# A change to a kernel

A Trainium2 kernel in Tile. Each change is traced through the code before it is run; then its result is given, and at the end why.

## The inputs

From the reference program:

~~~python
D_MODEL = 1024
BATCH = 1
SEQ = 256
DEPTH = 2
N_A = DEPTH // 2
N_B = DEPTH - N_A
CONV_WIDTH = 31
N_HEADS = 8
HEAD_DIM = 64
V_DIM = 2 * HEAD_DIM
QK_WIDTH = 2 * N_HEADS * HEAD_DIM
V_WIDTH = N_HEADS * V_DIM
N_BUCKETS = 32
MAX_DISTANCE = 128
Q_BLOCK = 128
N_EXPERTS = 16
N_GROUPS = 4
EXPERTS_PER_GROUP = N_EXPERTS // N_GROUPS
TOP_K = 2
D_EXPERT = 512
ALPHA = (2.0 * DEPTH) ** 0.25
BETA = (8.0 * DEPTH) ** -0.25
LN_EPS = 1e-5
DEPTH_2 = 1
ATTN_HEADS = 8
ATTN_KV_GROUPS = 2
IDX_HEADS = 4
IDX_DIM = 64
TOPK_MAX = 256
NUM_BUCKETS = 32
HGRN_HEADS = 4
HGRN_DIM = 128
HGRN_CHUNK = 64
CONV_W = 512
CONV_K = 3
D_FF = 4 * D_MODEL
ATTN_W = ATTN_HEADS * HEAD_DIM
KV_W = ATTN_KV_GROUPS * HEAD_DIM
HGRN_W = HGRN_HEADS * HGRN_DIM
N_BRANCH = 3
EPS = 1e-6
SPLITS = (ATTN_W, KV_W, KV_W,
          IDX_HEADS * IDX_DIM, IDX_DIM, IDX_HEADS,
          HGRN_W, HGRN_W, HGRN_W, HGRN_W,
          CONV_W, CONV_W, CONV_W,
          N_BRANCH * D_MODEL)
def setup_inputs(seed=0):
    out = dict(first_inputs(seed))
    for name, value in second_inputs(seed + 1).items():
        if name != "x":
            out[name + "_2"] = value
    return out
def setup_inputs(seed=0):
    import zlib
    import numpy as np
    out = dict(_drawn_inputs(seed))
    spreads = {}
    factors = {'b_subln_g': 2.743,
     'q_norm_g_2': 8.0,
     'k_norm_g_2': 8.0,
     'hgrn_norm_g_2': 8.0,
     'ln_mlp_g_2': 3.355}
    for name, (base, spread) in spreads.items():
        noise = np.random.default_rng([zlib.crc32(name.encode()), seed]).standard_normal(out[name].shape)
        drawn = base * np.exp(spread * noise) if base else spread * noise
        out[name] = __import__('jax').numpy.asarray(drawn.astype(out[name].dtype))
    for name, factor in factors.items():
        out[name] = (out[name] * factor).astype(out[name].dtype)
    return out
~~~

## The kernel

This version passes the check below. Parts that the changes do not touch are left out, as marked.

~~~python
import math
from contextlib import ExitStack, contextmanager
import numpy as np
import concourse.bass as bass
import concourse.tile as tile
from concourse import mybir
from concourse._compat import with_exitstack
from concourse.bass import ds
from concourse.masks import make_identity
F32 = mybir.dt.float32
F32R = mybir.dt.float32r
BF16 = mybir.dt.bfloat16
# ... lines 13 to 16 left out
PSUM = bass.MemoryType.PSUM
P = 128
T = 256
D = 1024
KD = D // P
# ... lines 22 to 27 left out
CW = 31
# ... lines 29 to 41 left out
TQ, TB = 4, 8
class Weights:
    def __init__(self, kernel, srcs, depth):
        self.kernel, self.srcs, self.depth = kernel, srcs, depth
        self.loaded, self.parts, self.splits = [], [], 0
    def load(self):
        cols = self.srcs[len(self.loaded)]
        k, m = cols[0].shape[0] // P, sum(c.shape[1] for c in cols)
        u, o = self.kernel.unit([k, m], kind="R"), 0
        for c in cols:
            self.kernel.nc.sync.dma_start(u[:, :, o:o + c.shape[1]], c.rearrange("(k p) n -> p k n", p=P))
            o += c.shape[1]
        self.loaded.append(u)
    def split(self):
# ... lines 56 to 58 left out
        k, m = u.shape[1] // 2, u.shape[2]
        src = u[:, half * k:half * k + k]
        t = self.kernel.unit([2, k, m], F32R, kind="W")
        late = self.kernel.tc.keep_in_program_order if self.splits < 2 or 4 <= self.splits < 6 else lambda i: i
        late(nc.scalar.copy(t[:, 0], src))
        late((nc.gpsimd if self.splits == 2 or self.splits % 4 == 3 else nc.vector).tensor_sub(t[:, 1], src, t[:, 0].bitcast(F32)))
        if half == 0:
            self.parts.append([])
# ... lines 67 to 73 left out
class Kernel:
    def __init__(self, ctx, tc, a, dbg=None):
        self.tc, self.nc, self.a = tc, tc.nc, a
        self.dbg = dbg or {}
        self.consts = ctx.enter_context(tc.tile_pool(name="consts", bufs=1))
        self.dram = ctx.enter_context(tc.tile_pool(name="dram", bufs=1, space=bass.MemoryType.DRAM))
        self.early, self.rings, self.units = {}, [], FIRST
        self.fresh()
    def fresh(self):
        self.x = [[self.consts.tile([P, 512], F32, name="x", tag="x", bufs=4) for _ in range(2)] for _ in range(2)]
# ... lines 84 to 91 left out
    def weights(self, bufs):
        with self.tc.tile_pool(name=f"ring{bufs}", bufs=bufs, side="right", reuse_waits="tile") as ring:
            self.rings = self.rings + [ring] * bufs
            yield
    @contextmanager
    def phase(self, name):
        with self.tc.tile_pool(name=name, bufs=1, reuse_waits="tile") as c, \
                self.tc.tile_pool(name=name + "_ps", bufs=1, space=PSUM, reuse_waits="tile") as self.ps:
            yield c
    def bank(self, shape=(P, 512), name="b", dt=F32, tag="b", bufs=8):
        return self.ps.tile(list(shape), dt, name=name, tag=tag, bufs=bufs)
    def unit(self, shape, dt=F32, kind=""):
# ... lines 104 to 109 left out
        return ring.tile([P] + list(shape), dt, name="w", tag="w")
    def rows(self, src, kind=""):
        k, n = src.shape[0] // P, src.shape[1]
        assert k * n <= UNIT
        t = self.unit([k, n], kind=kind)
        self.nc.sync.dma_start(t, src.rearrange("(k p) n -> p k n", p=P))
        return t
    def setup(self):
        nc, c, a = self.nc, self.consts, self.a
        self.ones = self.layers.tile([P, P], BF16, name="ones")
        nc.vector.memset(self.ones, 1.0)
        nc.scalar.activation(self.c.tile([P, 1], F32, name="table"), self.ones[:, :1], AF.Sigmoid)
        first = c.tile([P, P + NPC], F32, name="first")
        self.wdw = self.c.tile([P, KD * 32 + 32], F32, name="wdw")
        self.load_x(0)
        nc.scalar.dma_start(first, a["first"])
        self.load_x(1)
        self.ident, self.pc = first[:, :P], first[:, P:P + NPC]
        self.second = second = c.tile([P, SECOND], F32, name="second")
        self.caus, o = second[:, :P], P
        self.iota, o = second[:, o:o + CAP], o + CAP
        self.desc, o = second[:, o:o + 4], o + 4
        self.before, o = second[:, o:o + 16], o + 16
        self.halves, o = second[:, o:o + 2], o + 2
        self.rw, o = second[:, o:o + KD * NE].rearrange("p (k e) -> p k e", e=NE), o + KD * NE
        self.rb, o = second[:, o:o + NE], o + NE
        self.rwg = self.layers.tile([P, 2, KD, NE], F32, name="rwg")
        self.rsc = self.layers.tile([P, 2, 2, NE], F32, name="rsc")
        self.aff = c.tile([P, 2, NE], F32, name="aff")
        self.alpha = self.layers.tile([P, P], F32, name="alpha")
        nc.gpsimd.tensor_scalar(self.alpha, self.ident, ALPHA, None, op0=OP.mult)
        self.upper = self.layers.tile([P, P], BF16, name="upper")
        nc.gpsimd.affine_select(out=self.upper, in_=self.ones, compare_op=OP.is_gt, fill=0.0, base=0,
                                pattern=[[1, P]], channel_multiplier=-1)
    def load_x(self, t):
        for h in range(2):
            self.nc.sync.dma_start(self.x[t][h], self.a["x"][0, t * P:(t + 1) * P, h * 512:h * 512 + 512])
    def warm(self, n, b):
        for _ in range(n):
            self.tc.keep_in_program_order(
                self.nc.tensor.matmul(b.rearrange("p (i n) -> p i n", i=4), self.ones,
                                      self.ones[:, None, :].to_broadcast([P, 4, P]), start=True, stop=True))
    def distance_rows(self):
        nc = self.nc
        tb, r = (self.consts.tile(s, F32, name=n, tag="x", bufs=4) for s, n in (([33, 400], "tables"), ([16, 384], "rows")))
        nc.sync.dma_start(tb, self.a["tables"])
        b = self.bank(name="db", tag="cvb", bufs=2)
        nc.tensor.matmul(b[:16, :384], tb[:, :16], tb[:, 16:], start=True, stop=True)
        nc.vector.tensor_copy(r, b[:16, :384])
        return r
    def tables(self, rows):
# ... lines 161 to 168 stand in the diff
        lb, lr = tmp[:, :24].rearrange("p (i h) -> p i h", h=4), tmp[:, 24:28]
        ll = tmp[:, 32:160].rearrange("p (a d) -> p a d", d=64)
        nc.vector.tensor_mul(ll, lp[:, :, 0], lp[:, :, 1])
        nc.vector.tensor_reduce(lr[:, 0:2], ll, axis=AX.X, op=OP.add)
        nc.scalar.activation(lr[:, 2:4], lr[:, 0:2], AF.Exp)
        self.nlam = nlam = self.consts.tile([P, 1], F32, name="nlam")
        nc.vector.tensor_sub(nlam, lr[:, 3:4], lr[:, 2:3])
        nc.vector.tensor_scalar(nlam, nlam, -LAM0, None, op0=OP.add)
        self.lb = self.consts.tile([P, 2, 4], F32, name="lb2")
        self.gain2 = self.consts.tile([P, 2, KD], F32, name="gain2")
        for i, n in enumerate(("ln_ffn_g", "ln_ffn_b")):
            nc.vector.tensor_mul(self.gain2[:, i], self.param(n, KD, KD), self.param("ln_mix_g_2", 0, KD))
        low, one, lna, ln1, gap = lb[:, 2], lb[:, 3], lb[:, 4], self.lb[:, 0], self.lb[:, 1]
        raw = self.param("hgrn_lb_2", 0, 4)
        nc.vector.tensor_sub(lb[:, 0], raw, raw)
        nc.scalar.activation(lb[:, 0], lb[:, 0], AF.Exp)
        nc.vector.reciprocal(lb[:, 1], lb[:, 0])
        nc.vector.tensor_mul(lb[:, 1], lb[:, 0], lb[:, 1])
        nc.vector.tensor_sub(low, lb[:, 1], lb[:, 1])
        nc.vector.tensor_scalar(one, low, -1.0, 1.0, op0=OP.mult, op1=OP.add)
        nc.scalar.activation(ln1, one, AF.Ln)
        nc.vector.tensor_scalar(lb[:, 5], low, 1e-19, None, op0=OP.max)
        nc.scalar.activation(lna, lb[:, 5], AF.Ln)
        nc.vector.tensor_scalar(lb[:, 5], low, 0.0, NEG, op0=OP.is_le, op1=OP.mult)
        nc.vector.tensor_add(lna, lna, lb[:, 5])
        nc.vector.tensor_sub(gap, lna, ln1)
    def router(self, onesm):
        nc, c = self.nc, self.c
        g, b = (self.param(n, 0, 16).rearrange("p (l k) -> p l k", l=2)[:, :, :, None].to_broadcast([P, 2, KD, NE])
                for n in ("ln_mix_g", "ln_mix_b"))
        rw = self.rw[:, None].to_broadcast([P, 2, KD, NE])
        t = c.tile([P, 2, KD, NE], F32, name="rwb", tag="sg", bufs=2)
        r = c.tile([P, 2, 2, NE], F32, name="rsum", tag="sg", bufs=2)
        nc.gpsimd.tensor_mul(self.rwg, rw, g)
        nc.gpsimd.tensor_mul(t, rw, b)
        for i, v in enumerate((self.rwg, t)):
            nc.vector.tensor_reduce(r[:, :, i], v.rearrange("p l k e -> p l e k"), axis=AX.X, op=OP.add)
        o = self.bank((P, 4 * NE), name="rsb", tag="cvb", bufs=2)
        nc.tensor.matmul(o, onesm, r.rearrange("p l i e -> p (l i e)"), start=True, stop=True)
        nc.scalar.mul(self.rsc, o.rearrange("p (l i e) -> p l i e", l=2, i=2), float(D))
    def route_half(self, t, h, yT, banks):
        b = banks((P, 4, P))
# ... lines 211 to 221 left out
    def bcast_rows(self, v, n=P):
        return bass.AP(tensor=v.tensor, offset=v.offset, ap=[[0, n]] + [list(x) for x in v.ap])
# ... lines 224 to 266 left out
    def parts(self, y, src):
        self.nc.scalar.copy(y[:, 0], src)
        self.nc.vector.tensor_sub(y[:, 1], src, y[:, 0].bitcast(F32))
    def proj(self, shape=(P, 512)):
        return self.bank(shape, name="pr", tag="pr", bufs=4)
    def work(self, shape=(P, 512)):
        return self.bank(shape, name="wk", tag="wk", bufs=4)
# ... lines 274 to 277 left out
    def rsqrt_steps(self, pool, out, v, eps, n, scale=1.0, sub=None, tags=None):
        nc = self.nc
        n, bufs = ([n], 2) if isinstance(n, int) else (list(n), 1)
# ... lines 281 to 289 left out
        if sub is None:
            yield nc.vector.tensor_scalar(half, v, 0.5 * scale, 0.5 * eps, op0=OP.mult, op1=OP.add)
        else:
            yield nc.vector.scalar_tensor_tensor(half, v, eps, sub, op0=OP.add, op1=OP.subtract)
            yield nc.vector.tensor_scalar(half, half, 0.5, None, op0=OP.mult)
        yield nc.vector.tensor_scalar(i[:, 0], half.bitcast(I32), 1, None, op0=OP.arith_shift_right)
        yield nc.vector.tensor_scalar(neg, half, -1.0, None, op0=OP.mult)
        yield nc.vector.tensor_scalar(i[:, 1], i[:, 0], -1.0, float(0x5EF75A86), op0=OP.mult, op1=OP.add)
        for k in range(3):
            if n == [1]:
                yield nc.vector.scalar_tensor_tensor(q, y, y, neg, op0=OP.mult, op1=OP.mult)
            else:
                yield nc.vector.tensor_mul(q, y, y)
                yield nc.vector.tensor_mul(q, q, neg)
            dst = out if k == 2 else s[3]
            yield nc.vector.scalar_tensor_tensor(dst, q, 1.5, y, op0=OP.add, op1=OP.mult)
# ... lines 306 to 309 left out
    def moments(self, pool, src):
        nc, n, out = self.nc, len(src[0]), []
        for _ in src:
            out.append([pool.tile(s, F32, name=name, tag=name + str(n), bufs=2)
                        for name, s in (("st", [P, n, 6]), ("mv", [P, 2]), ("lrs", [P, 1]))])
        def stats(h0=0, h1=n):
            for h in range(h0, h1):
                for (st, _, _), v in zip(out, src):
                    nc.vector.bn_stats(st[:, h], v[h])
# ... lines 319 to 323 left out
        return [(mv[:, 0:1], rs, mv[:, 1:2]) for _, mv, rs in out], stats, steps
    def normalized(self, pool, src, moments):
        nc = self.nc
        ((m0, r0, _), (m1, r1, sh)), stats, steps = moments
        with self.tc.manual_schedule(engines={nc.vector.engine}):
            stats(2)
            steps()
            nc.vector.scalar_tensor_tensor(sh, m1, -1.0, r1, op0=OP.mult, op1=OP.mult)
            for h in range(2):
                nc.vector.tensor_scalar(self.x[0][h], src[0][h], m0, r0, op0=OP.subtract, op1=OP.mult)
                self.tc.keep_in_program_order(nc.scalar.activation(self.x[1][h], src[1][h], AF.Identity, scale=r1, bias=sh))
    def features(self, out, k0, gain, bias=None, tmp=None):
        nc = self.nc
        for kk in range(0, len(out), 2):
# ... lines 338 to 341 left out
            for k in range(2):
                o, g = out[kk + k], gain(k0 + kk + k)
                if bias is None:
# ... lines 345 to 347 left out
                v, c, late = both[:, k], bias(k0 + kk + k), self.tc.keep_in_program_order
                if k:
                    late(nc.scalar.activation(v, b[:, k], AF.Identity, scale=g, bias=c))
                    late(nc.scalar.copy(o[:, 0], v))
                else:
                    late(nc.scalar.activation(o[:, 0], b[:, k], AF.Identity, scale=g, bias=c))
                    late(nc.vector.tensor_scalar(v, b[:, k], g, c, op0=OP.mult, op1=OP.add))
                late(nc.vector.tensor_sub(o[:, 1], v, o[:, 0].bitcast(F32)))
    def mixed_norm(self, pool, layer, t, yT, banks):
# ... lines 357 to 359 left out
        with self.tc.manual_schedule(engines={nc.vector.engine}):
            ((mean, rs, sh),), stats, steps = self.moments(pool, [x])
            stats()
# ... lines 363 to 369 left out
            for v in x:
                if t:
                    nc.scalar.activation(v, v, AF.Identity, scale=rs, bias=sh)
                else:
                    nc.vector.tensor_scalar(v, v, mean, rs, op0=OP.subtract, op1=OP.mult)
    def conv(self):
        nc, a = self.nc, self.a
        with self.phase("cv") as c:
# ... lines 378 to 384 left out
            sqs = self.bank((P, T), name="sqs", tag="sqs", bufs=1)
            m0 = c.tile([P, T], F32, name="m0")
            wts, part = {}, {}
            def glu(ct):
                if ct % 2 == 0:
                    wts[1], wts[0] = self.unit([KD, T], kind="g"), self.unit([KD, T], kind="g")
                    n = P if ct == 0 else T
                    for c0 in range(0, T, n):
                        for j in (1, 0):
                            src = w1[:, j * D + ct * P + c0:j * D + ct * P + c0 + n]
                            nc.sync.dma_start(wts[j][:, :, c0:c0 + n], src.rearrange("(k p) n -> p k n", p=P))
                b = self.bank(name="pw1", tag="pw", bufs=4)
                for s in (1, 0):
                    for k in range(KD):
                        nc.tensor.matmul(b[:, s * T:(s + 1) * T], wts[s][:, k, ct % 2 * P:ct % 2 * P + P], xT[:, k],
                                         start=k == 0, stop=k == KD - 1)
                hp[ct] = c.tile([P, T + TQ * TB], F32, name="hp", bufs=3)
                nc.gpsimd.memset(hp[ct][:, :CW - 1], 0.0)
                nc.gpsimd.memset(hp[ct][:, T + CW - 1:], 0.0)
                sg = c.tile([P, T], F32, name="sg", bufs=2)
                nc.scalar.activation(sg, b[:, T:], AF.Sigmoid, bias=self.param("a_b_pw1", 8 + ct))
                nc.vector.scalar_tensor_tensor(hp[ct][:, CW - 1:T + CW - 1], b[:, :T], self.param("a_b_pw1", ct), sg,
                                               op0=OP.add, op1=OP.mult)
                n = T + TQ * (TB - 1)
                xs[ct] = c.tile([P, 4, n], F32, name="xs", bufs=2)
                for q in range(4):
                    for j in range(TQ):
                        dst, src = xs[ct][32 * j:32 * j + 32, q], hp[ct][32 * q:32 * q + 32, j:j + n]
                        if (q + j) % 2:
                            nc.scalar.copy(dst, src)
                        else:
                            nc.vector.tensor_copy(dst, src)
            def diagonals(ct):
                u = self.unit([2, 4 * TB, 32], kind="S")
                for i in range(2):
                    w = self.wdw[:, (ct + i) * 32:(ct + i) * 32 + 32, None].to_broadcast([P, 32, 32])
                    nc.gpsimd.tensor_mul(u[:, i], self.wdw[:, None, KD * 32:].to_broadcast([P, 32, 32]), w)
                    dg[ct + i] = u[:, i].rearrange("p (q b) n -> p q b n", q=4)
            def taps(ct):
                pc = self.bank((P, T), name="cvb", tag="cvb", bufs=2)
                for b in range(TB):
                    for q in range(4):
# ... lines 427 to 434 stand in the diff
                    nc.vector.tensor_sub(cv[:, 0], cv[:, 0], m0)
                else:
                    nc.vector.scalar_tensor_tensor(cv[:, ct], pc, bias, m0, op0=OP.add, op1=OP.subtract)
# ... lines 438 to 446 stand in the diff
            raw, w2, late = {}, {}, self.tc.keep_in_program_order
            def halved(h, k, eng):
                w2[h, k] = hi, lo = [self.unit([4, 512], F32R, kind="p") for _ in range(2)]
                late(nc.scalar.copy(hi, raw[h, k]))
                late(eng.tensor_sub(lo, raw[h, k], hi.bitcast(F32)))
            with self.tc.manual_schedule(engines={nc.tensor.engine}):
                self.warm(WARM[0], self.bank(name="warm", tag="pw", bufs=4))
                xT = self.transposed(c)
# ... lines 455 to 460 stand in the diff
                    if n % 2 and n + 1 < KD:
                        diagonals(n + 1)
                    if n == 1:
                        nc.sync.dma_start(self.second, a["second"])
# ... lines 465 to 488 stand in the diff
            dm, rstd = tmp[0][:, 0], tmp[0][:, 1]
            steps = [[v.rearrange("p (i n) -> p i n", i=2) for v in vs]
                     for vs in ((tmp[0][:, 2], tmp[0][:, 3], tmp[1][:, 0]), (tmp[1][:, 1], tmp[1][:, 2], tmp[1][:, 3]))]
            hT = c.tile([P, KD, T], F32R, name="hT", tag="xT"), self.unit([KD, T], F32R, kind="h")
            rs = [slice(t * P, (t + 1) * P) for t in range(2)]
            for r in rs:
                late(nc.scalar.copy(dm[:, r], mean[:, r]))
            with self.tc.manual_schedule(engines={nc.vector.engine}):
                for r in rs:
                    nc.vector.tensor_mul(m2[:, r], dm[:, r], dm[:, r])
                for _ in zip(*[self.rsqrt_steps(c, rstd[:, r], sqs[:, r], LN_EPS, P, sub=m2[:, r], tags=v)
                               for r, v in zip(rs, steps)]):
                    pass
                for r in rs:
                    for q in range(0, KD, 2):
                        v = cv[:, q:q + 2, r]
                        nc.vector.tensor_sub(v, v, dm[:, None, r].to_broadcast([P, 2, P]))
                        nc.vector.tensor_mul(v, v, rstd[:, None, r].to_broadcast([P, 2, P]))
            for r in rs:
                for k in range(0, KD, 2):
                    v = cv[:, k:k + 2, r]
                    for i in range(2):
                        nc.scalar.activation(v[:, i], v[:, i], AF.Silu, scale=self.param("a_ln_g", k + i),
                                             bias=self.param("a_ln_b", k + i))
                    nc.scalar.copy(hT[0][:, k:k + 2, r], v)
                    nc.vector.tensor_sub(hT[1][:, k:k + 2, r], v, hT[0][:, k:k + 2, r].bitcast(F32))
            halved(1, 1, nc.vector)
            o = {}
            yT = c.tile([P, KD, T], F32, name="yT", tag="cv")
            for t in range(2):
                for h in range(2):
                    o[t, h] = self.bank(name="pj", tag="pw", bufs=4)
                    for k in range(4):
                        nc.tensor.matmul(o[t, h][:, k * P:(k + 1) * P], self.param("a_b_pw2", 4 * h + k).to_broadcast([P, P]),
                                         self.ident, start=k == 0, stop=False)
                    nc.tensor.matmul(o[t, h], self.alpha, self.x[t][h], start=False, stop=False)
            banks = lambda s: self.bank(s, name="rt", tag="cvb", bufs=2)
            for h, j, t in ((0, 0, 0), (0, 1, 0), (0, 0, 1), (0, 1, 1), (1, 0, 0), (1, 1, 0), (1, 0, 1), (1, 1, 1)):
                for k in range(4):
                    for x, w in ((0, 0), (0, 1), (1, 0)):
                        nc.tensor.matmul(o[t, h], hT[x][:, 4 * j + k, t * P:(t + 1) * P], w2[h, j][w][:, k],
# ... lines 530 to 536 left out
    def route(self, c, then):
# ... lines 538 to 541 left out
        nc.vector.tensor_add(sel, aff, self.rb[:, None, :].to_broadcast([P, 2, NE]))
# ... lines 543 to 548 left out
        si, sj = s4[:, :, :, None].to_broadcast([P, 8, 4, 4]), s4[:, :, None, :].to_broadcast([P, 8, 4, 4])
        before = self.before[:, None, :].to_broadcast([P, 8, 16]).rearrange("p a (i j) -> p a i j", j=4)
        nc.vector.tensor_add(pr[:, :, 0:3], s4[:, :, 1:4], s4[:, :, 0:1].to_broadcast([P, 8, 3]))
        nc.vector.tensor_add(pr[:, :, 3:5], s4[:, :, 2:4], s4[:, :, 1:2].to_broadcast([P, 8, 2]))
# ... lines 553 to 558 left out
        nc.vector.tensor_tensor(gq, gs, gm.to_broadcast([P, 2, 4]), OP.is_equal)
        nc.vector.tensor_add(gt, gt, eq)
        nc.vector.tensor_mul(gq, gq, self.desc[:, None, :].to_broadcast([P, 2, 4]))
# ... lines 562 to 564 left out
        nc.vector.tensor_tensor(gq, gq, gm.to_broadcast([P, 2, 4]), OP.is_equal)
        mask = c.tile([P, 2, NE], BF16, name="mask")
        nc.vector.tensor_mul(mask.rearrange("p t (g i) -> p (t g) i", i=4), cnt,
                             gq.rearrange("p t g -> p (t g)")[:, :, None].to_broadcast([P, 8, 4]))
# ... lines 569 to 576 left out
        with self.tc.manual_schedule(engines={nc.vector.engine}):
# ... lines 578 to 582 left out
            nc.vector.tensor_mul(gate, w, ws.to_broadcast([P, 2, NE]))
# ... lines 584 to 586 left out
    def expert_rows(self, layer, e, kk, kind=""):
        w = self.unit([2, 2, FE], kind=kind)
        for j, name in enumerate(("moe_w_gate", "moe_w_up")):
            src = self.a[name][layer][e][kk * P:(kk + 2) * P]
            self.nc.sync.dma_start(w[:, :, j], src.rearrange("(k p) n -> p k n", p=P))
# ... lines 592 to 596 left out
    def moe(self, layer):
# ... lines 598 to 600 left out
        with self.phase("moe") as c:
# ... lines 602 to 612 left out
            def onehots(g, slot):
# ... lines 614 to 616 left out
                for r in [slice(0, 1), slice(1, 2)] if g == 0 else [slice(0, 2)]:
                    n = r.stop - r.start
                    nc.vector.tensor_tensor(oh[g][:, r], self.iota[:, None, None, :].to_broadcast([P, n, 4, CAP]),
                                            slot[:, r, e, None].to_broadcast([P, n, 4, CAP]), OP.is_equal)
# ... lines 621 to 630 left out
            gain, bias = (self.pc[:, PARAMS[n][0] + 8 * layer:] for n in ("ln_mix_g", "ln_mix_b"))
            parts, xT = [(t, d) for t in range(2) for d in range(2)], {}
            def turned(n):
# ... lines 634 to 637 left out
                for k in range(4):
                    f, v = 4 * d + k, xT[n][:, k]
                    if k % 2:
                        nc.vector.tensor_scalar(v, b[:, k], gain[:, f:f + 1], bias[:, f:f + 1], op0=OP.mult, op1=OP.add)
                    else:
                        nc.scalar.activation(v, b[:, k], AF.Identity, scale=gain[:, f:f + 1], bias=bias[:, f:f + 1])
# ... lines 644 to 649 left out
            def gather(g, qs=range(4)):
                for q in qs:
                    b = self.bank(name="gb", tag="m", bufs=2).rearrange("p (k s) -> p k s", k=2)
                    v = xg[g, q] = c.tile([P, 2, 4 * CAP], F32, name="xg", bufs=4) if g + q else first
                    for i in range(2):
                        k = 2 * q + i
                        for n, (t, src) in enumerate(((0, xh), (0, xl), (1, xh), (1, xl))):
                            nc.tensor.matmul(b[:, i], src[t][:, k * P:(k + 1) * P],
                                             oh[g][:, t].rearrange("p e s -> p (e s)"), start=n == 0, stop=n == 3)
                    for i in range(2):
                        k = 2 * q + i
                        if i:
                            nc.vector.tensor_scalar(v[:, i], b[:, i], gain[:, k:k + 1], bias[:, k:k + 1], op0=OP.mult, op1=OP.add)
                        else:
                            nc.scalar.activation(v[:, i], b[:, i], AF.Identity, scale=gain[:, k:k + 1], bias=bias[:, k:k + 1])
# ... lines 665 to 692 left out
            def transposes(p):
# ... lines 694 to 697 left out
                hT = self.consts.tile([P, 2, 2, P], F32, name="hT", tag="x", bufs=4)
# ... lines 699 to 706 left out
            def scaled(p, d, y, late=lambda i: i):
                yh, yl = (self.consts.tile([P, 512], F32R, name=name, tag="x", bufs=4) for name in ("yh", "yl"))
# ... lines 709 to 711 left out
            def down(p, hT):
                w = [self.rows(wd[2 * p + i][2 * n * P:2 * n * P + 2 * P]) for n in range(2) for i in range(2)]
# ... lines 714 to 721 left out
            def last_rows(p, w):
                for n in range(2):
                    if n:
                        yield
                    for j in range(0, 4, 2):
                        for i in range(2):
                            src = wd[2 * p + i][:, n * 512:n * 512 + 512].rearrange("(k p) n -> p k n", p=P)
                            self.last_rows = nc.sync.dma_start(w[2 * n + i][:, j:j + 2], src[:, j:j + 2]).ins
# ... lines 730 to 791 left out
            self.overflow(c, layer, gate, slot, most, acc, [[xh[t], xl[t]] for t in range(2)], gain, bias, lambda: moments[1](0, 2))
            self.fresh()
            self.normalized(c, acc, moments)
    def overflow(self, c, layer, gate, slot, most, acc, x, gain, bias, then):
# ... lines 796 to 802 left out
                    mybir.DependencyClass.NoSync, mybir.DependencyReason.DATA), reason="behind the weights")
        with tc.If(n > CAP):
            over = c.tile([P, 2, NE], F32, name="over")
            nc.vector.scalar_tensor_tensor(over, slot, float(CAP), gate, op0=OP.is_gt, op1=OP.mult)
            xT = []
            for k in range(KD):
                if k % 2 == 0:
                    two = self.consts.tile([P, 2, T], F32, name="oxT", tag="x", bufs=4)
                    xT += [two[:, 0], two[:, 1]]
                v = c.tile([P, 2, P], F32, name="ox", tag="xg", bufs=4)
                for t in range(2):
                    nc.vector.tensor_add(v[:, t], *(z[:, k * P:k * P + P].bitcast(F32) for z in x[t]))
                b = self.bank((P, T), name="oxb", tag="gu", bufs=2)
                for t in range(2):
                    nc.tensor.transpose(b[:, t * P:(t + 1) * P], v[:, t], self.ident)
                nc.scalar.activation(xT[k], b, AF.Identity, scale=gain[:, k:k + 1], bias=bias[:, k:k + 1])
            with tc.For_i(0, NE, 1) as e:
                col = c.tile([P, 2], F32, name="ocol")
                nc.vector.tensor_copy(col, over[:, :, ds(e, 1)].rearrange("p t o -> p (t o)"))
                for f in range(FE // P):
                    b = self.bank(name="ogu", tag="gu", bufs=2)
                    for j, name in enumerate(("moe_w_gate", "moe_w_up")):
                        for i in range(2):
                            w = c.tile([P, 4, P], F32, name="ow", tag="xg", bufs=4)
                            src = a[name][layer][ds(e, 1), i * 512:i * 512 + 512, f * P:(f + 1) * P]
                            nc.gpsimd.dma_start(w, src.rearrange("o (k p) n -> p (o k) n", p=P))
                            for k in range(4):
                                nc.tensor.matmul(b[:, j * T:(j + 1) * T], w[:, k], xT[4 * i + k],
                                                 start=i + k == 0, stop=i + k == 4)
                    h = c.tile([P, T], F32, name="oh_", tag="xg", bufs=4)
                    nc.scalar.activation(h, b[:, :T], AF.Silu)
                    nc.vector.tensor_mul(h, h, b[:, T:])
                    for d in range(2):
                        w = c.tile([P, 512], F32, name="owd", tag="xg", bufs=4)
                        src = a["moe_w_down"][layer][ds(e, 1), f * P:(f + 1) * P, d * 512:d * 512 + 512]
                        nc.gpsimd.dma_start(w, src.rearrange("o p n -> p (o n)"))
                        for t in range(2):
                            y = self.bank(name="oy", tag="m", bufs=2)
                            nc.tensor.matmul(y, h[:, t * P:(t + 1) * P], w, start=True, stop=True)
                            ys = c.tile([P, 512], F32, name="oys", tag="xg", bufs=4)
                            nc.scalar.copy(ys, y)
                            nc.vector.scalar_tensor_tensor(acc[t][d], ys, col[:, t:t + 1], acc[t][d],
# ... lines 845 to 851 stand in the diff
        heads = [w[:, s + c:s + c + 256] for s in (0, 512) for c in (0, 256) for w in (kv, q)]
        values = [kv[r:r + 512, D + s:D + s + 512] for s in (0, 512) for r in (0, 512)]
        return [[w] for w in heads + values + [o[r:r + 512, c:c + 512] for c in (0, 512) for r in (0, 512)]]
    def attention(self):
        nc, a = self.nc, self.a
        with self.phase("at") as c:
            xk = [u[:, k] for u in [self.unit([4, 2, T], F32R, "X") for _ in range(2)] for k in range(4)]
            gb = c.tile([P, 2, D], F32, name="gb", tag="pp")
            self.spread(gb, 0)
            def turned():
                self.features(xk, 0, lambda k: self.param("ln_ffn_g", k), lambda k: self.param("ln_ffn_b", k),
                              lambda: c.tile([P, 2, T], F32, name="xf", tag="p", bufs=2))
            def affine(i):
                if not i:
                    for pr in range(4):
                        bias.append(c.tile([P, 2, T], F32, name="bias", tag="bias", bufs=4))
                        self.tc.keep_in_program_order(self.toeplitz(bias[pr], self.biases[0], 2 * pr))
                    return
                if i == 1:
                    return
                for t, h in ((0, 0), (0, 1), (1, 0), (1, 1))[2 * i - 4:max(2 * i - 2, 0)]:
                    s, x = slice(h * 512, h * 512 + 512), self.x[t][h]
                    self.tc.keep_in_program_order(nc.vector.tensor_mul(x, x, gb[:, 0, s]))
                    nc.gpsimd.tensor_add(x, x, gb[:, 1, s])
                if i == 3:
                    self.dump("x2")
            sg = c.tile([P, 1], F32, name="sg")
            nc.vector.tensor_scalar(sg, self.param("b_subln_g"), 1.0 - LAM0, None, op0=OP.mult)
            pps, bias = [], []
            kq, vb, ot, v = {}, {}, [], {}
            def project(s, j, half):
                def run(w):
                    for m in range(2):
                        b, i = self.proj(), (s, 2 * half + m)
                        self.feat(b, w, m * P, xk)
                        if i not in kq:
                            kq[i] = c.tile([P, 2, T], F32, name="kq", tag="kq", bufs=4)
                        o = kq[i][:, j]
                        nc.scalar.copy(o, b[:, T:])
                        nc.vector.tensor_add(o, o, b[:, :T])
                return [None], run
            def scores(s, pr):
                if not pps:
                    pps.append(c.tile([P, 8, 3 * P], F32, name="pp", tag="pp"))
# ... lines 896 to 904 left out
                for i, q in tiles:
                    for hh in range(2):
                        nc.vector.scalar_tensor_tensor(q[:, hh], sb[hh][:, (0 if i else T):(T if i else 3 * P)], 0.125,
                                                       bias[pr][:, hh, P * (1 - i):], op0=OP.mult, op1=OP.add)
                    nc.vector.tensor_reduce(sm[:, i, :, 0], q, axis=AX.X, op=OP.max, negate=True)
                    for hh in range(2):
                        nc.scalar.activation(q[:, hh], q[:, hh], AF.Exp, bias=sm[:, i, hh, 0:1], accum_out=sm[:, i, hh, 1:2])
# ... lines 912 to 914 left out
                for i, q in tiles:
                    nc.vector.tensor_mul(q, q, sm[:, i, :, 1:2].to_broadcast([P, 2, P * (i + 1)]))
# ... lines 917 to 926 left out
            def values(s, half):
                def run(w):
                    if not half:
                        vb[s] = [self.proj() for _ in range(2)]
                    for t in range(2):
                        self.tokm(vb[s][t], xk, t, w, 4 * half, not half, half)
                        if half:
                            v[t, s] = c.tile([P, 4, P], F32, name="v", tag="bias", bufs=4)
                            nc.scalar.copy(v[t, s], vb[s][t].rearrange("p (h d) -> p h d", d=P))
                return [None], run
            def means():
# ... lines 938 to 941 left out
                for i in range(2):
# ... lines 943 to 951 left out
                        on[i, s] = c.tile([P, 4, P], F32, name="on", tag="kq" if i else "p", bufs=4 if i else 2)
# ... lines 953 to 955 left out
                    for s in range(2):
                        nc.vector.tensor_mul(on[i, s], ob[i, s], rs[i][:, s, :, None].to_broadcast([P, 4, P]))
# ... lines 958 to 978 left out
            def load():
                g.append(c.tile([P, KD, T], F32, name="yT", tag="pp"))
# ... lines 981 to 984 left out
            jobs.append(score.pop(0))
# ... lines 986 to 997 left out
    def index(self, c, hT, r):
# ... lines 999 to 1008 left out
        sq = c.tile([P, 128], F32, name="ksq", tag="cs", bufs=2)
# ... lines 1010 to 1018 left out
        def queries(w):
# ... lines 1020 to 1022 left out
            for t in range(2):
                nc.scalar.mul(self.v2[:, t], ak[t][:, 128:256].rearrange("p (g d) -> p g d", g=2), r[:, 0, t:t + 1])
                nc.scalar.mul(iw[:, t], ak[t][:, 320:324], r[:, 1, t:t + 1])
                for g in range(2):
                    nc.scalar.activation(sq[:, :64], ak[t][:, 64 * g:64 * g + 64], AF.Square, scale=r[:, 0, t:t + 1],
                                         accum_out=ks[:, t, 0, g:g + 1])
            self.rsqrt(c, ks[:, :, 1], ks[:, :, 0], EPS, (2, 2), 1.0 / 64)
            nc.vector.tensor_mul(ks[:, :, 1], ks[:, :, 1], r[:, 0, :, None].to_broadcast([P, 2, 2]))
            for t in range(2):
                k2 = ak[t][:, :128].rearrange("p (g d) -> p g d", g=2)[:, :, None, :].to_broadcast([P, 2, 2, 64])
                nc.vector.tensor_mul(kn[:, t, 0:2], k2, ks[:, t, 1, :, None, None].to_broadcast([P, 2, 2, 64]))
                nc.scalar.mul(kn[:, t, 2], ak[t][:, 256:320][:, None, :].to_broadcast([P, 2, 64]), r[:, 0, t:t + 1])
# ... lines 1035 to 1046 left out
        def scores(i):
# ... lines 1048 to 1054 left out
            for hh in range(2):
                rl = c.tile([P, 2, n], F32, name="rl", tag="bias", bufs=2)
# ... lines 1057 to 1074 left out
    def dsa(self, c, hT, r):
# ... lines 1076 to 1081 left out
        def queries(half):
            def run(w):
# ... lines 1084 to 1087 left out
                if half:
# ... lines 1089 to 1092 left out
                    nc.vector.tensor_mul(rq[:, :, 1], rq[:, :, 1], r[:, 0, :, None].to_broadcast([P, 2, 8]))
                    for t in range(2):
                        nc.vector.tensor_mul(qn[:, t].rearrange("p (h d) -> p h d", d=64),
                                             aq[t].rearrange("p (h d) -> p h d", d=64),
                                             rq[:, t, 1, :, None].to_broadcast([P, 8, 64]))
# ... lines 1098 to 1104 left out
        def biases(pr):
            b = bs[pr] = c.tile([P, 2, 3 * P], F32, name="bias", tag="bias", bufs=2)
            self.toeplitz(b[:, :, :T], self.biases[1], 2 * pr)
            nc.gpsimd.tensor_add(b[:, :, T:], b[:, :, P:T], self.sel[:, None, T:].to_broadcast([P, 2, P]))
            nc.gpsimd.tensor_add(b[:, :, :T], b[:, :, :T], self.sel[:, None, :T].to_broadcast([P, 2, T]))
        def scores(pr):
            if pr == 0:
                biases(0)
            if pr < 3:
                biases(pr + 1)
# ... lines 1115 to 1124 left out
            for i in (1, 0):
                q = p[pr][:, :, T * (1 - i):T * (1 - i) + P * (i + 1)]
                nc.vector.tensor_reduce(sm[:, i, :, 0], q, axis=AX.X, op=OP.max, negate=True)
                for hh in range(2):
                    nc.scalar.activation(q[:, hh], q[:, hh], AF.Exp, bias=sm[:, i, hh, 0:1], accum_out=sm[:, i, hh, 1:2])
            nc.vector.reciprocal(sm[:, :, :, 1], sm[:, :, :, 1])
            for i in (1, 0):
                q = p[pr][:, :, T * (1 - i):T * (1 - i) + P * (i + 1)]
                nc.vector.tensor_mul(q, q, sm[:, i, :, 1:2].to_broadcast([P, 2, P * (i + 1)]))
        def values(pr):
# ... lines 1135 to 1137 left out
            for hh in range(2):
# ... lines 1139 to 1141 left out
                pT.append(c.tile([P, 3 * P], F32, name="pT", bufs=2))
# ... lines 1143 to 1156 left out
    def hgrn(self, c, hT, r, rT):
# ... lines 1158 to 1161 left out
        at = c.tile([P, 2, 4, P], F32, name="hat")
# ... lines 1163 to 1182 left out
        def decay():
# ... lines 1184 to 1187 left out
            nc.scalar.activation(l1, e, AF.Ln, bias=1.0)
            nc.vector.scalar_tensor_tensor(kk, z, 0.0, l1, op0=OP.max, op1=OP.add)
            nc.vector.scalar_tensor_tensor(pre, z, 0.0, l1, op0=OP.min, op1=OP.subtract)
            for h in range(4):
                nc.scalar.activation(kk[:, h], kk[:, h], AF.Exp, scale=-1.0, bias=ln1[:, h:h + 1])
                nc.vector.tensor_scalar(e[:, h], pre[:, h], -1.0, gap[:, h:h + 1], op0=OP.mult, op1=OP.add)
        def forget():
# ... lines 1195 to 1197 left out
            nc.scalar.activation(l1, l1, AF.Ln, bias=1.0)
# ... lines 1199 to 1202 left out
        def diagonal():
            for t in range(2):
# ... lines 1205 to 1208 left out
                nc.vector.tensor_mul(at[:, t], b, self.ident[:, None, :].to_broadcast([P, 4, P]))
# ... lines 1210 to 1212 left out
        def factors(lv):
# ... lines 1214 to 1222 left out
            if lv < 7:
                n = 4 * T // (2 * m)
                nc.gpsimd.tensor_add(half(suf, 0, m), half(suf, 0, m),
                                     half(pre, 1, m)[:, :, m - 1:m].to_broadcast([P, n, m]))
                nc.gpsimd.tensor_add(half(pre, 1, m), half(pre, 1, m),
                                     half(pre, 0, m)[:, :, m - 1:m].to_broadcast([P, n, m]))
        def level(lv):
            x = xs[lv]
            for t in range(2 if lv < 7 else 1):
# ... lines 1232 to 1235 left out
                if lv < 7:
                    nc.vector.copy_predicated(at[:, t], levels[:, lv, None, :].to_broadcast([P, 4, P]), b)
# ... lines 1238 to 1248 left out
        def norm(t):
# ... lines 1250 to 1260 left out
            nc.vector.tensor_mul(on, o, ss[:, t, 1, :, None].to_broadcast([P, 4, P]))
# ... lines 1262 to 1283 left out
    def short_conv(self, c, hT, rT):
        nc = self.nc
        u = c.tile([P, 4, T + 2], F32, name="cu")
        cc = c.tile([P, 4, T], F32, name="cc")
        y = c.tile([P, 4, 2, T], F32R, name="yc")
        nc.gpsimd.memset(u[:, :, 0:2], 0.0)
        def block(part, half):
            def run(w):
                for j in range(2):
# ... lines 1293 to 1295 left out
                    if part == 0:
# ... lines 1297 to 1301 left out
                    if part == 1:
# ... lines 1303 to 1313 left out
            return [[self.w_in((3652, 4164, 3140)[part] + 256 * half, 256)]], run
        return y, [block(part, half) for part in range(3) for half in range(2)]
# ... lines 1316 to 1370 left out
    def mlp(self, c):
# ... lines 1372 to 1414 left out
        for f in range(n + 1):
            if f < n:
                jobs.append(up(f))
            if f == 1:
                jobs.append(((), squares))
            if f:
                jobs.append(down(f - 1))
# ... lines 1422 to 1424 left out
    def block2(self):
        with self.phase("b2") as c:
# ... lines 1427 to 1437 left out
            def affine():
                sq = c.tile([P, 2, D], F32, name="sq", tag="gt", bufs=3)
# ... lines 1440 to 1445 left out
                for h in range(2):
                    for t in range(2):
                        s = slice(h * 512, h * 512 + 512)
                        nc.scalar.activation(sq[:, t, s], self.x[t][h], AF.Square, accum_out=r[:, 2 + h, t:t + 1])
# ... lines 1450 to 1452 left out
                nc.vector.tensor_copy(sq[:, 0, :T].rearrange("p (t n) -> p t n", t=2), r[:, 0, :, None].to_broadcast([P, 2, P]))
                b = self.work((P, T))
                for t in range(2):
                    nc.tensor.transpose(b[:, t * P:(t + 1) * P], sq[:, 0, t * P:(t + 1) * P], self.ident)
# ... lines 1457 to 1464 left out
            def dumps():
                for name, y in (("y_attn", ya), ("y_hgrn", yh), ("y_conv", yc)):
                    if name in self.dbg:
                        d = c.tile([P, 4, T], F32, name="dmp", tag="hx", bufs=2)
                        for k in range(4):
                            for t in range(2):
                                r = slice(t * P, t * P + P)
                                src = y[:, t, k] if name == "y_hgrn" else y[:, k, :, r]
                                self.nc.vector.tensor_add(d[:, k, r], src[:, 0].bitcast(F32), src[:, 1].bitcast(F32))
# ... lines 1474 to 1477 left out
            for name, i in ((n[0], int(n[1:])) for n in PLAN.split()):
                jobs.append(lists[name][i] if name in lists else ((), steps[name][i]))
# ... lines 1480 to 1484 left out
PARAMS, NPC = {}, 0
# ... lines 1486 to 1492 left out
def laid_out(v):
    i, row = np.arange(P), lambda x: np.broadcast_to(np.reshape(x, (1, -1)), (P, np.size(x)))
    twice = lambda x: np.concatenate([x, x], axis=-1) if x.shape[-1] == 64 else x
    f = np.float32
    first = [np.eye(P, dtype=f)] + [twice(v[n]).reshape(-1, P).T for n in PARAMS]
    taps = np.concatenate([v["a_w_dw"][0], np.zeros((TQ * TB - CW, D), f)]).reshape(TB, TQ, KD, 4, 32)
    taps = taps.transpose(1, 4, 2, 3, 0).reshape(P, KD * 32)
    taps = np.concatenate([taps, (i[:, None] % 32 == np.arange(32)[None, :]).astype(f)], axis=1)
# ... lines 1501 to 1506 left out
    tables = [np.concatenate([np.concatenate([v["rel_bias"], v["rel_bias_2"]], axis=1), pad]), bucket_onehots()]
    cat = lambda x: np.ascontiguousarray(np.concatenate(x, axis=1))
    return {"first": cat(first), "second": cat(second), "taps": cat([taps]), "tables": cat(tables), "levels": level_masks()}
# ... lines 1510 to 1519 left out
def build(ctx, tc, a, out, dbg=None, stop=None):
    a["out"] = out
    k = Kernel(ctx, tc, a, dbg)
    with k.weights(LASTING):
        with tc.tile_pool(name="layers", bufs=1) as k.layers, k.weights(RING - LASTING):
# ... lines 1525 to 1546 left out
def kernel(**inputs):
# ... lines 1548 to 1551 left out
    for name, v in arrays_of(inputs).items():
        arrays[f"in_{name}_dram"] = v
        args[name] = nc.dram_tensor(f"in_{name}_dram", v.shape, mybir.dt.from_np(v.dtype), kind="ExternalInput").ap()
# ... lines 1555 to 1559 left out
~~~

## The check

Each version is built for the chip and then run in the instruction-level simulator with its race detector on. The run must end, and the outputs must be finite and agree with the reference within bounds. A version can fail by a data race, a semaphore race, a deadlock, NaN or inf, wrong values, a read of memory that it has not written, or a refusal by the build. The simulator fills memory that was never written with NaN and refuses most reads of bytes that still belong to an earlier tile. Tile gives a tile its slot at its first write; tiles of one tag take their slots in the order in which the code first writes them, while other ready work may be reordered; a deadlock over slots is found when the kernel is built.

## Change 1, to the kernel above

~~~diff
--- before.py
+++ after.py
@@ -161,8 +161,8 @@
         nc = self.nc
         self.biases = []
         for i in range(2):
-            d = self.dram.tile([8, P, 384], F32, name=f"bias{i}")
-            nc.sync.dma_start(d, rows[8 * i:8 * i + 8, None, :].to_broadcast([8, P, 384]))
+            d = self.dram.tile([8, 384], F32, name=f"bias{i}")
+            nc.gpsimd.dma_start(d, rows[8 * i:8 * i + 8])
             self.biases.append(d)
     def small(self, c, lp):
         nc, tmp = self.nc, c.tile([P, 256], F32, name="tmp", tag="hh", bufs=3)
@@ -427,8 +427,11 @@
                         nc.tensor.matmul(pc[32 * q:32 * q + 32], dg[ct][:, q, b], xs[ct][:, q, TQ * b:TQ * b + T],
                                          start=b == 0, stop=b == TB - 1)
                 bias = self.param("a_b_dw", ct)
+                if ct:
+                    yield
                 if ct == 0:
                     nc.vector.tensor_scalar(cv[:, 0], pc, bias, None, op0=OP.add)
+                    yield
                     mb = self.bank((P, T), name="m0b", tag="mean", bufs=1)
                     nc.tensor.matmul(mb, onesm, cv[:, 0], start=True, stop=True)
                     nc.scalar.mul(m0, mb, float(KD))
@@ -438,9 +441,7 @@
             def stats(ct):
                 if ct == 0:
                     part["mean"] = self.bank((P, T), name="mean", tag="mean", bufs=1)
-                if ct % 2 == 0:
-                    part["sq"] = self.consts.tile([P, 2, T], F32, name="sq", tag="x", bufs=4)
-                sq = part["sq"][:, ct % 2]
+                sq = c.tile([P, T], F32, name="sq")
                 nc.scalar.activation(sq, cv[:, ct], AF.Square)
                 nc.tensor.matmul(part["mean"], onesm, cv[:, ct], start=ct == 0, stop=ct == KD - 1)
                 nc.tensor.matmul(sqs, onesm, sq, start=ct == 0, stop=ct == KD - 1)
@@ -455,6 +456,7 @@
                 glu(0)
                 nc.sync.dma_start(self.wdw, a["taps"])
                 diagonals(0)
+                ends = []
                 for n in range(1, KD + 2):
                     if n < KD:
                         glu(n)
@@ -465,24 +467,33 @@
                     if n == 3:
                         rows = self.distance_rows()
                     if n == 4:
+                        self.tables(rows)
+                    if n == 5:
                         self.router(onesm)
-                        self.tables(rows)
-                    if n == KD - 1:
+                    if n == KD - 2:
                         for h in range(2):
                             for k in range(2):
                                 raw[h, k] = self.rows(a["a_w_pw2"][0][k * 512:k * 512 + 512, h * 512:h * 512 + 512], "r")
+                        self.fresh()
+                        for t in range(2):
+                            self.load_x(t)
                         self.ahead(0, EARLY)
                     if n == KD:
+                        stats(n - 3)
                         stats(n - 2)
                     if n <= KD:
-                        taps(n - 1)
-                    if n != KD and 0 <= n - 2:
+                        ends.append(taps(n - 1))
+                        next(ends[-1])
+                    if n > 1:
+                        for end in ends:
+                            next(end, None)
+                        ends.clear()
+                    if n < KD and 0 <= n - 3:
+                        stats(n - 3)
+                    if n == KD + 1:
                         stats(n - 2)
                     if n >= KD - 1:
                         halved(*divmod(n - KD + 1, 2), nc.vector)
-            self.fresh()
-            for t in range(2):
-                self.load_x(t)
             mean = part["mean"]
             m2 = c.tile([P, T], F32, name="m2", tag="sg", bufs=2)
             tmp = [c.tile([P, 4, T], F32, name="tmp", tag="xs", bufs=2) for _ in range(2)]
@@ -845,7 +856,7 @@
                                                            op0=OP.mult, op1=OP.add)
             then()
     def toeplitz(self, t, d, h):
-        src = bass.AP(tensor=d.tensor, offset=d.offset + P * 384 * h + 127, ap=[[383, P], [P * 384, t.shape[1]], [1, T]])
+        src = bass.AP(tensor=d.tensor, offset=d.offset + 384 * h + 127, ap=[[-1, P], [384, t.shape[1]], [1, T]])
         return self.nc.gpsimd.dma_start(t, src)
     def attention_blocks(self):
         kv, q, o = self.a["w_kv"], self.a["b_w_q"][0], self.a["b_w_o"][0]
~~~

### Trace

1. The diff, hunk by hunk.
 - `tables`: DRAM tiles `bias0/1` shrink from `[8, P, 384]` to `[8, 384]`. The write moves from the sync queue to the gpsimd queue.
 - `taps`: becomes a generator, with a `yield` after the matmuls (ct > 0) or after the first `tensor_scalar` (ct = 0).
 - `stats`: `sq` becomes `c.tile([P, T])`, one buffer, instead of half of a `consts` tile of tag `x`.
 - Loop: `ends` is added; `tables` stays at n = 4; `router` moves to n = 5; the `raw` loads and `ahead` move from n = 7 to n = 6; `fresh`/`load_x` move into n = 6; `stats` is rescheduled.
 - `toeplitz`: offset `384 * h + 127`, steps `[-1, P]`, `[384, 2]`, `[1, T]`.

2. DRAM values. The old write put row h at every p. The old read took address `P*384*h + 127 + 383p + j`, which is row p, column 127 − p + j. The new read takes `384h + 127 − p + j`, the same column of row h. Column range: p = 127, j = 0 gives 0; p = 0, j = 255 gives 382, below 384. With h = 2·3 and the second head, the top address is 384·7 + 382 = 3070 of 3072. Values and bounds agree.

3. Is the new operand legal? The negative step is on the DRAM side only. The SBUF side is `t`, whose dim 0 is the partitions, as the DGE needs. Each (p, head) run is 256 contiguous fp32, 1 KiB, and a descriptor carries its own address, so a descending outer step needs no special form. Runs overlap in the source, and a source may repeat. The Trainium skill does not say that a DMA source step must be positive, so a refusal cannot be derived, though some risk stays. The write source `rows[8:16]` starts at partition 8, on a DMA, with equal `[8, 384]` shapes and F32 on both sides, so there is no cast.

4. Is the DRAM read ordered after the DRAM write? Both are now on the gpsimd queue, and by the Trainium skill's DMA page the same queue does not order two DMAs; a completion wait is needed. The read AP names `tensor=d.tensor`, so Tile sees that tile. The write covers elements 0 to 3071. Whether a reader's extent is taken from its lowest element 384h or from its start 384h + 127, it meets that write. The dependency is therefore found and a wait emitted. The earlier code used the same kind of hand-built AP, only ascending.

5. Generator by hand.
 - n = 1: `taps(0)`; `next` issues its matmuls into `pc` and writes `cv[:, 0] = pc + bias`. `n > 1` is false, so it stays in `ends`.
 - n = 2: `taps(1)` issues matmuls and yields. Then the ends run in order: `taps(0)` does the `mb` matmul, `m0`, and the subtraction; `taps(1)` computes `cv[:, 1]` with `m0`. `m0` is written before its first reader.
 - n = 5: `taps(4)` issues, then ends in the same trip.
 - n = 8: `taps(7)` issues and ends. n = 9: `ends` is empty.
 Each generator has one yield on its path, so `next(end, None)` finishes it.

6. Are PSUM slots enough for the delay? `cvb` has two. At n = 2 `pc0` has had its only read (`tensor_scalar`) and `pc1` is live. At n = 3 `db` comes before `pc2`, at a time when `pc0` and `pc1` both have their readers issued. At n = 5 `rsb` behaves likewise, and its reader is a scalar instruction with nothing behind it on PE. `m0b` and `mean` share one slot: `m0b` is first written at n = 2 and read by `nc.scalar.mul`; `mean` is first written by `stats(0)` at n = 3. The order closes it. The banks are pw 4, cvb 2, mean 1, sqs 1: eight.

7. Stats coverage. n = 3..7 gives `stats(0)..stats(4)`; n = 8 gives `stats(5)` and `stats(6)` before `taps(7)`; n = 9 gives `stats(7)`. Each index occurs once. `cv[:, 6]` is finished at n = 7, before `stats(6)`; `cv[:, 7]` is finished at n = 8. start at ct = 0 and stop at ct = 7 bracket both groups, in separate banks, so neither group's start clears the other's bits. `mean` is copied to `dm` only after the loop.

8. Does the single-buffer `sq` hang? `Square` of ct + 1 waits for the `sqs` matmul of ct, which stands earlier on PE than every matmul that reads the new `sq`. At n = 8, PE order is mean5, sqs5, mean6, sqs6. No cycle. The size is 1 KiB per partition. Lines 378 to 384 are left out, so neither the total nor another `sq` tag there can be checked; the growth is small.

9. Tag `x` slots. Initially there are four x tiles, read by `transposed`. `tb` and `r` at n = 3 take released ones. `fresh` at n = 6 needs all four: `tb` is last read by the `db` matmul and `r` by the two DMAs of `tables` at n = 4, both earlier in program order. `load_x` on sync waits for the gpsimd DMAs, and those wait only for the vector copy into `r`, which needs the `tables` load already ahead on sync. No loop. Were `sq` still in tag `x`, four live x tiles would starve it; its move to `c` removes that.

10. Does anything read the old `self.x` after n = 6? `xT = self.transposed(c)` is before the loop. The next printed use is `nc.tensor.matmul(o[t, h], self.alpha, self.x[t][h], ...)`, after the loop, which wants the reloaded x. The new load uses the same addresses of `a["x"]`.

11. Ring order. At n = 6 `glu(6)` takes two units before the `raw` block. `glu(7)` takes none, and `diagonals` last runs at n = 5 (for 6 and 7). So between the new and old places of `raw` no other unit is taken; the sequence is unchanged. The raw slots may be freed by `taps(5)` or later, but no later tap needs a sync DMA queued behind raw: the last w1 loads are in front. The halves start at n = 7, after `raw`. The contents of `ahead` are left out; its unit order stays the same.

12. Router at n = 5. It reads `rw` from `second`, loaded at n = 1. Its `sg` tiles are 1 KiB and 512 B, rotated through two slots along with glu's `sg`, whose vector reader is issued in each trip. `rwg` and `rsc` are first needed in the routing after the loop.

13. Weighing. No fault follows from the printed lines. The riskiest access is the descending DRAM read: a builder refusal or a mishandled dependency would show there. Its bounds (0 to 3070) and its overlap with the whole-tile write close it. The second risk is SBUF space for the added 1 KiB. The forecast is a pass.

Verdict before the run: it passes the check (chance of passing: 80 in 100).

### Result

The version was refused by the build.

~~~text
ValueError: I-3007: neuron-cc cannot compile the DMA traced at kernel.py:860. Its source access pattern on bias0_481 is [[-1, 128], [384, 2], [1, 256]] ([step, count] in elements, after Bass reshaped it to match the other side), starting at element 127. Dim 0 has a step of -1, and only a later dim may step backwards through DRAM. Issue one DMA for each step of dim 0, or copy in forward order and reorder afterwards (a matmul with a flipped identity reverses the partitions of finite values).
  line 1569, in kernel: r = _run(nc, [arrays], core_ids=[0])
~~~

## Trying a fix

The message refuses the DMA at kernel.py:860, the one in `toeplitz`, for the source `[[-1, 128], [384, 2], [1, 256]]` from element 127. Dim 0 has count 128, the partitions of `t`; its step comes from `ap=[[-1, P], ...]`, which the change put in place of `[383, P]`. Step 3 of the trace held that form to be legal; the build allows a backward DRAM step only in a later dim. Partition p needs columns 127 - p to 382 - p. A single `[8, 384]` row can give them only by a descending dim 0. A repair has to supply an ascending step: with one row copy per partition, 384 - 1 = 383 moves one copy on and one column back. So both sides of `bias0/1` need the P copies; 128 separate DMAs or a flip through PSUM would disturb more.

~~~diff
--- before.py
+++ after.py
@@ -162,6 +162,6 @@
         self.biases = []
         for i in range(2):
-            d = self.dram.tile([8, 384], F32, name=f"bias{i}")
-            nc.gpsimd.dma_start(d, rows[8 * i:8 * i + 8])
+            d = self.dram.tile([8, P, 384], F32, name=f"bias{i}")
+            nc.gpsimd.dma_start(d, rows[8 * i:8 * i + 8, None, :].to_broadcast([8, P, 384]))
             self.biases.append(d)
     def small(self, c, lp):
@@ -857,5 +857,5 @@
             then()
     def toeplitz(self, t, d, h):
-        src = bass.AP(tensor=d.tensor, offset=d.offset + 384 * h + 127, ap=[[-1, P], [384, t.shape[1]], [1, T]])
+        src = bass.AP(tensor=d.tensor, offset=d.offset + P * 384 * h + 127, ap=[[383, P], [P * 384, t.shape[1]], [1, T]])
         return self.nc.gpsimd.dma_start(t, src)
     def attention_blocks(self):
~~~

Every DRAM step is now non-negative, and the read is the one that passed before the change. Partition 127 starts at 127 + 383 * 127 = 48768, which is column 0 of copy 127, so values and bounds hold. The write stays on the gpsimd queue but now has 8 * 128 = 1024 runs, a modest new risk. The refusal may have hidden a fault in the moved `fresh`, the router or the new `sq`; the trace of their orders found none. Chance of passing: 80 in 100.

The patched version passed the check.

The pass confirms that the forward read over row copies is accepted and gives right values; the patched version was not run on a chip. For the check the patch cures the fault. It gives up the smaller `[8, 384]` tiles and keeps the gpsimd write and the rescheduling. The try's "only by a descending dim 0" holds for one DMA from a row stored forward, but its conclusion that both sides need the P copies is too wide: the message also names one DMA for each step of dim 0, or a copy in forward order that is reordered afterwards, though no such version was run.

## Why change 1 failed

The rule rests on the build's message alone: the outermost dim of a DMA's DRAM source may not step backwards, even when every address is in range. Before the change, P stored copies of each row protected these lines, since moving one copy on and one column back is still a forward step.

On a chip. The build refuses this version, so no program exists and nothing reaches a chip.

The trace in hindsight. Step 3 went wrong. It asked whether the new operand was legal and saw that "The negative step is on the DRAM side only". It then assumed that "a descending outer step needs no special form" because a descriptor carries its own address. That argument concerns what a DMA engine can move, not what the compiler accepts. The step admitted that "some risk stays", yet step 13 closed the risk with bounds and overlap, which say nothing about the sign of a step.

The printed code gave a hint. The earlier pattern spent a P-fold copy of every row, although `[-1, P]` over one row names the same columns. That detour suggests avoidance of a backward dim 0, though it does not state the rule.

Step 12 miscounts one tile: `r` is `[P, 2, 2, NE]` in F32, which with 16 experts is 64 elements or 256 B per partition, not 512 B. The slip changes nothing, since the slots of a tag are sized to its largest tile, here 1 KiB.

To carry over. When a change rewrites a hand-built DRAM source pattern of a DMA, check the sign of the dim 0 step apart from bounds and values; the build refused -1 there, and its message allows a backward step only in a later dim.
